# A change to a kernel

A Trainium2 kernel in Tile for eight cores. Each change is traced through the code before it is run; then its result is given, and at the end why.

## The inputs

From the reference program:

~~~python
D_MODEL = 2048
BATCH = 1
SEQ = 256
DEPTH = 2
N_A = DEPTH // 2
N_B = DEPTH - N_A
DIFF_HEADS = 16
DIFF_HEAD_DIM = D_MODEL // DIFF_HEADS // 2
DIFF_V_DIM = 2 * DIFF_HEAD_DIM
SB_HEADS = 16
SB_HEAD_DIM = D_MODEL // SB_HEADS
D_FF = -(-8 * D_MODEL // (3 * 256)) * 256
N_BUCKETS = 32
MAX_DISTANCE = 128
Q_BLOCK = 128
RMS_EPS = 1e-5
kernel_name = "yoco_diff_stickbreaking_trunk"
_drawn_inputs = setup_float32
def setup_float32(seed: int = 0) -> dict:
    key = jax.random.key(0)
    ks = jax.random.split(key, 20)
    D, F = D_MODEL, D_FF
    f32 = jnp.float32
    def w(k, shape, fan_in):
        return jax.random.normal(k, shape, f32) * (fan_in ** -0.5)
    def gain(k, shape):
        return 1.0 + 0.02 * jax.random.normal(k, shape, f32)
    return {
        "x": jax.random.normal(ks[0], (BATCH, SEQ, D), f32),
        "rel_bias": 0.5 * jax.random.normal(ks[1], (N_BUCKETS, DIFF_HEADS), f32),
        "attn_norm_g": gain(ks[2], (DEPTH, D)),
        "ffn_norm_g": gain(ks[3], (DEPTH, D)),
        "diff_w_qkv": w(ks[4], (N_A, D, 3 * D), D),
        "diff_w_o": w(ks[5], (N_A, D, D), D),
        "diff_lambda_q1": 0.1 * jax.random.normal(ks[6], (N_A, DIFF_HEAD_DIM), f32),
        "diff_lambda_k1": 0.1 * jax.random.normal(ks[7], (N_A, DIFF_HEAD_DIM), f32),
        "diff_lambda_q2": 0.1 * jax.random.normal(ks[8], (N_A, DIFF_HEAD_DIM), f32),
        "diff_lambda_k2": 0.1 * jax.random.normal(ks[9], (N_A, DIFF_HEAD_DIM), f32),
        "diff_subln_g": gain(ks[10], (N_A, DIFF_V_DIM)),
        "kv_norm_g": gain(ks[11], (D,)),
        "sb_w_kv": w(ks[12], (D, 2 * D), D),
        "sb_w_q": w(ks[13], (N_B, D, D), D),
        "sb_w_o": w(ks[14], (N_B, D, D), D),
        "ffn_w_gate": w(ks[15], (DEPTH, D, F), D),
        "ffn_w_up": w(ks[16], (DEPTH, D, F), D),
        "ffn_w_down": w(ks[17], (DEPTH, F, D), F),
        "final_norm_g": gain(ks[18], (D,)),
    }
def setup_float32(seed=0):
    import zlib
    import numpy as np
    out = dict(_drawn_inputs(seed))
    spreads = {}
    factors = {'ffn_norm_g': 3.427,
     'diff_lambda_q1': 2.866,
     'diff_lambda_k2': 8.0,
     'diff_subln_g': 3.328,
     'kv_norm_g': 18.65,
     'final_norm_g': 8.072}
    for name, (base, spread) in spreads.items():
        noise = np.random.default_rng([zlib.crc32(name.encode()), seed]).standard_normal(out[name].shape)
        drawn = base * np.exp(spread * noise) if base else spread * noise
        out[name] = __import__('jax').numpy.asarray(drawn.astype(out[name].dtype))
    for name, factor in factors.items():
        out[name] = (out[name] * factor).astype(out[name].dtype)
    return out
def setup_inputs():
    return {k: jnp.asarray(v).astype(jnp.bfloat16) for k, v in setup_float32(0).items()}
~~~

## The kernel

This version passes the check below.

~~~python
import math
import ml_dtypes
import numpy as np
import concourse.bass as bass
from concourse import mybir
AF = mybir.ActivationFunctionType
OP = mybir.AluOpType
AX = mybir.AxisListType
F32 = mybir.dt.float32
BF = mybir.dt.bfloat16
FH = mybir.dt.float16
ET = mybir.EngineType
MESH = ("core_a", "core_b", "hbm")
GROUPS = [list(range(8))]
EPS = 1e-5
SC = 2.0 ** -5
BIG = -1.0e30
N_BUCKETS = 32
MAX_DISTANCE = 128
def input_shard_spec():
    col3 = (None, None, MESH)
    return {
        "rel_bias": (None, MESH),
        "ffn_norm_g": (None, MESH),
        "final_norm_g": (MESH,),
        "diff_w_o": col3,
        "sb_w_q": col3,
        "sb_w_o": col3,
        "ffn_w_gate": col3,
        "ffn_w_up": col3,
    }
def _bucket(n):
    max_exact = N_BUCKETS // 2
    n = np.maximum(n, 0)
    nf = np.maximum(n, 1).astype(np.float32)
    large = max_exact + (
        np.log(nf / np.float32(max_exact)).astype(np.float32)
        / np.float32(math.log(MAX_DISTANCE / max_exact))
        * np.float32(N_BUCKETS - max_exact)
    ).astype(np.int32)
    large = np.minimum(large, N_BUCKETS - 1)
    return np.where(n < max_exact, n, large)
def _bias_table():
    rel = 255 - np.arange(384)
    tab = np.zeros((33, 384), np.float32)
    b = _bucket(rel)
    for i in range(384):
        if rel[i] >= 0:
            tab[b[i], i] = 1.0
        else:
            tab[32, i] = BIG
    return tab
def kernel(tc, ins, outs):
    nc = tc.nc
    x = ins["x"]
    out = outs[0]
    pid = nc.sync.partition_id()
    tabs = np.zeros((128, 3, 128), np.float32)
    tabs[:, 0, :] = np.eye(128)
    tabs[:, 1, :] = np.eye(128)[::-1]
    qi = np.arange(128)
    tabs[:, 2, :] = np.where(qi[None, :] < qi[:, None], 0.0, BIG)
    tabs_d = nc.inline_tensor(tabs.astype(ml_dtypes.bfloat16), name="tabs")
    bias_d = nc.inline_tensor(_bias_table().astype(ml_dtypes.bfloat16), name="bias_onehot")
    prev_dma = []
    window = [790000]
    def wload(dst, src):
        d = nc.sync.dma_start(out=dst, in_=src)
        ahead = 0
        for p, size in reversed(prev_dma):
            if ahead >= window[0]:
                tc.add_manual_dep(
                    d.ins,
                    p.ins.name,
                    mybir.DependencyInfo(mybir.DependencyClass.Sync, mybir.DependencyReason.DATA),
                    reason="bounded prefetch",
                )
                break
            ahead += size
        prev_dma.append((d, 2 * int(np.prod(dst.shape))))
        return d
    with (
        tc.tile_pool(name="const", bufs=1) as cp,
        tc.tile_pool(name="weights", bufs=1) as wp,
        tc.tile_pool(name="gather", bufs=1) as gp,
        tc.tile_pool(name="work", bufs=2) as kp,
        tc.tile_pool(name="dram", bufs=1, space=bass.MemoryType.DRAM) as dp,
        tc.tile_pool(name="psum", bufs=1, space=bass.MemoryType.PSUM) as pp,
        tc.manual_schedule(engines={ET.PE, ET.SP, ET.DVE, ET.Activation, ET.Pool}),
    ):
        og = [gp.tile([128, 8, 256], FH, name=f"og{t}") for t in range(2)]
        hg = [gp.tile([128, 8, 128], F32, name=f"hg{t}") for t in range(2)]
        stats = [gp.tile([128, 3, 8], F32, name=f"stats{t}") for t in range(2)]
        ag = [[gp.tile([128, 8, n, 128], FH, name=f"ag{i}{t}") for i, n in enumerate((2, 2, 2))] for t in range(2)]
        fg = [gp.tile([128, 8, 129], F32, name=f"fg{t}") for t in range(2)]
        parts = [ag[t][0][:].rearrange("p r n f -> p r (n f)") for t in range(2)]
        kvg = [fg[t][:, :, 0:128] for t in range(2)]
        early = wp.tile([128, 6, 2048], BF, name="early", tag="wd")
        xn = [early[:, t] for t in range(2)]
        xT = early[:, 2:4].rearrange("p a n -> p (a n)").bitcast(FH).rearrange("p (j n) -> p j n", j=16)
        junk = early[:, 4]
        shared = [b[:] for t in range(2) for b in (og[t], hg[t], stats[t], *ag[t], fg[t])]
        def load_xn(t):
            for hf in range(2):
                C = slice(hf * 1024, hf * 1024 + 1024)
                wload(xn[t][:, C], x[0, t * 128:(t + 1) * 128, C])
        tabs_b = cp.tile([128, 3, 128], BF, name="tabs_b")
        bias_b = cp.tile([33, 384], BF, name="bias_b")
        nc.scalar.dma_start(out=bias_b[:], in_=bias_d[:])
        load_xn(0)
        grow = cp.tile([32, 128], BF, name="grow")
        grow2 = cp.tile([64, 128], BF, name="grow2")
        rb = cp.tile([33, 2], BF, name="rb")
        warm = cp.tile([128, 128], BF, name="warm")
        nc.vector.memset(warm[:], 1.0)
        nc.vector.memset(rb[:], 1.0)
        nc.vector.memset(grow[:], 0.0)
        nc.gpsimd.memset(grow2[:], 0.0)
        ag_ = ins["attn_norm_g"]
        fg_ = ins["ffn_norm_g"]
        nc.scalar.dma_start(out=rb[0:32, :], in_=ins["rel_bias"][:, :])
        nc.scalar.dma_start(out=tabs_b[:], in_=tabs_d[:])
        nc.scalar.dma_start(out=grow[0:16, :], in_=ag_[0].rearrange("(a b) -> a b", b=128))
        w_qkv = ins["diff_w_qkv"][0].rearrange("(j p) n -> p j n", p=128)
        wqkv0 = [wp.tile([128, 16, 256], BF, name=f"wqkv0_{i}") for i in range(3)]
        def load_cols(w, src, off, n):
            st = 16 // n
            for q in range(n):
                js = slice(q * st, (q + 1) * st)
                wload(w[:, js, :], src[:, js, off])
        def load_qkv(i):
            load_cols(wqkv0[i], w_qkv, bass.ds(pid * 256 + 2048 * i, 256), 2)
        xs = cp.tile([128, 2, 256], BF, name="xs")
        lamv = cp.tile([128, 4, 64], BF, name="lamv")
        gfin = cp.tile([128, 256], BF, name="gfin")
        load_qkv(1)
        load_qkv(0)
        load_qkv(2)
        load_xn(1)
        wload(xs[:], x[0].rearrange("(t p) n -> p t n", p=128)[:, :, bass.ds(pid * 256, 256)])
        for i, n in enumerate(("q1", "k1", "q2", "k2")):
            nc.gpsimd.dma_start(out=lamv[:, i, :], in_=ins[f"diff_lambda_{n}"][:, :].to_broadcast([128, 64]))
        def late_loads():
            rows = lambda ap: ap.rearrange("(a b) -> a b", b=128)
            nc.gpsimd.dma_start(out=grow2[0:2, :], in_=rows(fg_[0]))
            nc.gpsimd.dma_start(out=grow2[2:4, :], in_=rows(fg_[1]))
            nc.gpsimd.dma_start(out=grow2[4:5, :], in_=ins["diff_subln_g"][:, :])
            nc.gpsimd.dma_start(out=grow2[5:21, :], in_=rows(ins["kv_norm_g"][:]))
            nc.gpsimd.dma_start(out=grow2[21:37, :], in_=rows(ag_[1]))
            nc.gpsimd.dma_start(
                out=gfin[:], in_=ins["final_norm_g"][:].rearrange("(a b) -> a b", a=1).to_broadcast([128, 256])
            )
        full = slice(0, 256)
        def load_o(src, name, tag):
            w = wp.tile([128, 16, 256], BF, name=name, tag=tag)
            load_cols(w, src[0].rearrange("(j p) n -> p j n", p=128), full, 4)
            return w
        wg1 = wp.tile([128, 16, 768], BF, name="wg1")
        wg2 = wp.tile([128, 16, 640], BF, name="wg2")
        def load_gu(layer):
            g = ins["ffn_w_gate"][layer].rearrange("(j p) n -> p j n", p=128)
            u = ins["ffn_w_up"][layer].rearrange("(j p) n -> p j n", p=128)
            for w, d0, src, lo, hi, n in (
                (wg2, 0, u, 0, 256, 4),
                (wg1, 0, g, 0, 320, 4),
                (wg2, 256, g, 320, 704, 8),
                (wg1, 320, u, 256, 704, 8),
            ):
                load_cols(w[:, :, d0:d0 + hi - lo], src, slice(lo, hi), n)
        def load_down0():
            d = ins["ffn_w_down"][0]
            for lo, hi, i in ((0, 256, 0), (320, 448, 2), (448, 704, 3)):
                n = (hi - lo) // 128
                for k in range(n):
                    wload(wdl[:, i + k, :], d[bass.ds(pid * 704 + lo + 128 * k, 128), :])
            wload(wdl[0:64, 5, :], d[bass.ds(pid * 704 + 256, 64), :])
        def load_down1():
            d = ins["ffn_w_down"][1].rearrange("(r f) n -> r f n", r=8)
            mine = bass.ds(pid * 256, 256)
            for r in range(8):
                wload(wd[:, r, 0:2], d[r, 0:256, mine].rearrange("(i p) n -> p i n", p=128))
                wload(wd[:, r, 2:5], d[r, 320:704, mine].rearrange("(i p) n -> p i n", p=128))
            dx = ins["ffn_w_down"][1].rearrange("(s e f) n -> e f s n", e=2, f=704)
            for e in range(2):
                wload(wdx[e * 64:(e + 1) * 64], dx[e, 256:320, :, mine])
        wo0 = load_o(ins["diff_w_o"], "wo0", "wo0")
        load_gu(0)
        def load_l1():
            w_kv = ins["sb_w_kv"][:, :].rearrange("(j p) n -> p j n", p=128)
            wk1 = wp.tile([128, 16, 256], BF, name="wk1", tag="wqkv0_1")
            wv1 = wp.tile([128, 16, 256], BF, name="wv1", tag="wqkv0_2")
            load_cols(wk1, w_kv, bass.ds(pid * 256, 256), 4)
            wq1 = load_o(ins["sb_w_q"], "wq1", "wqkv0_0")
            load_cols(wv1, w_kv, bass.ds(pid * 256 + 2048, 256), 4)
            return wk1, wv1, wq1
        identb, flipb, maskb = tabs_b[:, 0, :], tabs_b[:, 1, :], tabs_b[:, 2, :]
        identf_t = cp.tile([128, 128], F32, name="identf")
        identf = identf_t[:]
        idsc = cp.tile([128, 128], F32, name="idsc")
        identh_t = cp.tile([128, 128], FH, name="identh")
        identh = identh_t[:]
        onesb = cp.tile([128, 1], BF, name="onesb")
        nc.vector.memset(onesb[:], 1.0)
        mhalf = cp.tile([128, 4], F32, name="mhalf")
        nc.vector.memset(mhalf[:], -0.5)
        zer = cp.tile([128, 256], F32, name="zer")
        nc.gpsimd.memset(zer[:], 0.0)
        hv, sq, rgs = [None, None], [None, None], [None, None]
        qz = cp.tile([128, 2, 2, 2, 128], FH, name="qz")
        nc.vector.memset(qz[:], 0.0)
        actl = [cp.tile([128, 6, 128], FH, name=f"actl{t}") for t in range(2)]
        asx = [cp.tile([128, 2, 128], FH, name=f"asx{t}") for t in range(2)]
        for t in range(2):
            nc.gpsimd.memset(asx[t][:], 0.0)
            nc.gpsimd.memset(actl[t][64:128, 5, :], 0.0)
        kT = cp.tile([128, 2, 256], FH, name="kT")
        vN = [cp.tile([128, 256], FH, name=f"vN{t}") for t in range(2)]
        kT1 = cp.tile([128, 2, 256], FH, name="kT1")
        qT1 = cp.tile([128, 2, 256], FH, name="qT1")
        vN1 = [cp.tile([128, 256], FH, name=f"vN1{t}") for t in range(2)]
        gcol = cp.tile([128, 64], F32, name="gcol")
        hank = cp.tile([128, 2, 256], BF, name="hank")
        nlam = cp.tile([128, 1], F32, name="nlam")
        def mmt():
            return pp.tile([128, 512], F32, name="mm", tag="mm", bufs=3)
        def tpt(dt, n):
            return pp.tile([128, n], dt, name="tp", tag="tp", bufs=2)
        def sct():
            return pp.tile([128, 512], F32, name="sc", tag="sc", bufs=2)
        def avt():
            return av_bank[:, 0:256]
        av_bank = pp.tile([128, 512], F32, name="av_bank")
        wmp = av_bank[:, 256:384]
        def setup_small():
            ps = tpt(BF, 32)
            nc.tensor.transpose(ps[:], grow[:], identb[0:32, 0:32])
            nc.vector.tensor_scalar_mul(gcol[:, 0:16], ps[:, 0:16], SC)
        def setup_g2():
            ps = tpt(BF, 64)
            nc.tensor.transpose(ps[:], grow2[:], identb[0:64, 0:64])
            nc.scalar.activation(gcol[:, 16:20], ps[:, 0:4], AF.Copy, scale=SC)
            nc.scalar.activation(gcol[:, 20:21], ps[:, 4:5], AF.Copy, scale=0.8)
            nc.scalar.copy(gcol[:, 21:53], ps[:, 5:37])
        def setup_bias():
            ps = mmt()
            nc.tensor.matmul(ps[0:2, 0:384], lhsT=rb[:], rhs=bias_b[:], start=True, stop=True)
            cb = cp.tile([2, 384], BF, name="cb")
            nc.vector.tensor_copy(cb[:], ps[0:2, 0:384])
            for m in range(2):
                row = cb[m:m + 1, 0:256]
                src = bass.AP(tensor=row.tensor, offset=row.offset, ap=[list(row.ap[0]), [1, 128], [1, 256]])
                nc.gpsimd.dma_start(out=hank[:, m, :], in_=src)
        def warmup(n):
            for _ in range(n):
                nc.tensor.matmul(wmp, lhsT=warm[:], rhs=warm[:], start=True, stop=True)
        def setup_lam():
            lp = cp.tile([128, 2, 64], F32, name="lp")
            nc.gpsimd.tensor_tensor(lp[:, 0, :], lamv[:, 0, :], lamv[:, 1, :], op=OP.mult)
            nc.gpsimd.tensor_tensor(lp[:, 1, :], lamv[:, 2, :], lamv[:, 3, :], op=OP.mult)
            ls = cp.tile([128, 2], F32, name="ls")
            for i in range(2):
                nc.scalar.activation(lp[:, i, :], lp[:, i, :], AF.Copy, accum_out=ls[:, i:i + 1])
            le = cp.tile([128, 2], F32, name="le")
            nc.scalar.activation(le[:], ls[:], AF.Exp)
            lam_init = 0.8 - 0.6 * math.exp(-0.3 * 0)
            nc.gpsimd.tensor_tensor(nlam[:], le[:, 1:2], le[:, 0:1], op=OP.subtract)
            nc.gpsimd.tensor_scalar(nlam[:], nlam[:], -lam_init, None, op0=OP.add)
        def rsqrt(ss, eps, name, n=1):
            r = kp.tile([128, n], F32, name=f"r{name}", tag=f"r{name}")
            if eps is not None:
                nc.gpsimd.tensor_scalar(ss, ss, eps, None, op0=OP.add)
            nc.gpsimd.tensor_tensor(r[:], ss, mhalf[:, 0:n], op=OP.pow)
            return r
        def bcast(r, name):
            ps = tpt(F32, 128)
            nc.tensor.matmul(ps[:], lhsT=r[:, 0:1].to_broadcast([128, 128]), rhs=identf, start=True, stop=True)
            rbc = kp.tile([128, 128], F32, name=f"rbc{name}", tag="rbc", bufs=4)
            nc.scalar.copy(rbc[:], ps[:])
            return rbc
        def bc2(ap, n):
            return ap.unsqueeze(1).to_broadcast([ap.shape[0], n, ap.shape[1]])
        def pair(ap):
            return ap.rearrange("p (a b) -> p a b", a=2)
        class Link:
            def __init__(self, cc):
                self.cc, self.n = cc, 0
            def send(self, dst, src, pat="R p f -> S p R f"):
                sem = self.cc.sems[self.n]
                self.n += 1
                inc = self.cc.remote_dma_broadcast_einops(dst, src, remote_sem=sem, repeat=pat)
                self.cc.wait_inc(sem, inc, acquire=[dst])
            def exchange(self, dst, src):
                sem = self.cc.sems[self.n]
                self.n += 1
                inc = self.cc.remote_dma_broadcast_einops(dst, src, remote_sem=sem, rearrange="R p S f -> S p R f")
                self.cc.wait_inc(sem, inc, acquire=[dst])
        link = [None]
        def send(*a):
            link[0].send(*a)
        def proj_T(w, rhs_of, ps, n=1, mid=None):
            st = 16 // n
            for q in range(n):
                for m in range(2):
                    for j in range(q * st, (q + 1) * st):
                        nc.tensor.matmul(
                            ps[:, m * 128:(m + 1) * 128],
                            lhsT=w[:, j, m * 128:(m + 1) * 128],
                            rhs=rhs_of(j),
                            start=j == 0 and m == 0,
                            stop=j == 15 and m == 1,
                        )
                    if mid and m == 0 and q == n - 1:
                        mid()
        def proj_N(w, lhs_of, ps, mid=None):
            for j in range(16):
                if mid and j == 8:
                    mid()
                nc.tensor.matmul(ps[:, 0:256], lhsT=lhs_of(j), rhs=w[:, j, :], start=j == 0, stop=j == 15)
        rx, rxb = [None, None], [None, None]
        def xpose(t, groups, on_act=()):
            T = slice(t * 128, (t + 1) * 128)
            for q in groups:
                ps = tpt(BF, 512)
                for i in range(4):
                    j = q * 4 + i
                    nc.tensor.transpose(ps[:, i * 128:(i + 1) * 128], xn[t][:, j * 128:(j + 1) * 128], identb)
                if q in on_act:
                    for i in range(4):
                        j = q * 4 + i
                        nc.scalar.activation(
                            xT[:, j, T], ps[:, i * 128:(i + 1) * 128], AF.Copy, scale=gcol[:, j:j + 1]
                        )
                else:
                    nc.vector.tensor_tensor(
                        xT[:, q * 4:q * 4 + 4, T],
                        ps[:].rearrange("p (a b) -> p a b", a=4),
                        gcol[:, q * 4:q * 4 + 4].unsqueeze(2).to_broadcast([128, 4, 128]),
                        op=OP.mult,
                    )
                if t == 0 and q < 3:
                    warmup(2)
        def xstat(t):
            ss = kp.tile([128, 2], F32, name="ssx")
            sc = 2048.0 ** -0.5 / 32.0
            nc.scalar.activation(junk[:, 0:1024], xn[t][:, 0:1024], AF.Square, scale=sc, accum_out=ss[:, 0:1])
            if t == 0:
                nc.scalar.activation(junk[:, 1024:], xn[t][:, 1024:], AF.Square, scale=sc, accum_out=ss[:, 1:2])
            else:
                nc.vector.tensor_tensor_reduce(
                    junk[:, 1024:2048], xn[t][:, 1024:2048], xn[t][:, 1024:2048], sc * sc, 0.0,
                    OP.mult, OP.add, ss[:, 1:2],
                )
            s1 = kp.tile([128, 1], F32, name="ssx1")
            nc.gpsimd.tensor_scalar(s1[:], ss[:, 0:1], ss[:, 1:2], EPS / 1024.0, op0=OP.add, op1=OP.add)
            rx[t] = rsqrt(s1[:], None, f"x{t}")
        def resid():
            for t in range(2):
                ps = tpt(BF, 256)
                for c in range(2):
                    nc.tensor.transpose(ps[:, c * 128:(c + 1) * 128], xs[:, t, c * 128:(c + 1) * 128], identb)
                hv[t] = kp.tile([128, 2, 128], F32, name=f"hTx{t}", tag=f"hT{t}", bufs=2)
                nc.scalar.copy(hv[t][:], pair(ps[:]))
        def gained(t, g0):
            rg = kp.tile([128, 2, 128], F32, name=f"rg{t}", tag=f"rg{t}", bufs=1)
            for c in range(2):
                nc.scalar.activation(rg[:, c, :], hv[t][:, c, :], AF.Copy, scale=gcol[:, g0 + c:g0 + c + 1])
            rgs[t] = rg
        kq = {}
        def k0_mm(t, mid=None):
            kq["k"] = mmt()
            proj_T(wqkv0[1], lambda j: xT[:, j, t * 128:(t + 1) * 128], kq["k"], 2 - t, mid)
        def k0_out(t):
            rxb[t] = bcast(rx[t], f"x{t}")
            nc.vector.tensor_tensor(
                kT[:, :, t * 128:(t + 1) * 128], pair(kq["k"][:, 0:256]), bc2(rxb[t][:], 2), op=OP.mult
            )
        def q0_mm(t, mid=None):
            kq["q"] = mmt()
            proj_T(wqkv0[0], lambda j: xT[:, j, t * 128:(t + 1) * 128], kq["q"], 2 - t, mid)
        def q0_out(t):
            ps = kq["q"]
            for s in range(2):
                P = slice(64 * s, 64 * s + 64)
                nc.vector.scalar_tensor_tensor(
                    qz[P, t, :, s, :], pair(ps[P, 0:256]), 0.125, bc2(rxb[t][P, :], 2), op0=OP.mult, op1=OP.mult
                )
        def v0(t):
            ps = mmt()
            proj_N(wqkv0[2], lambda j: xT[:, j, t * 128:(t + 1) * 128], ps)
            nc.scalar.activation(vN[t][:], ps[:, 0:256], AF.Copy, scale=rx[t][:])
        a_sb = [[None, None], [None, None]]
        pend = {}
        def scores0_a(t):
            n = 128 * (t + 1)
            vs, es = [], []
            for m in range(2):
                ps = sct()
                v = ps[:].rearrange("p (s k) -> p s k", s=2)[:, :, 0:n]
                vs.append(v)
                for s in range(2):
                    nc.tensor.matmul(v[:, s, :], lhsT=flipb, rhs=hank[:, m, 256 - n:256], start=True, stop=False)
                    nc.tensor.matmul(v[:, s, :], lhsT=qz[:, t, m, s, :], rhs=kT[:, m, 0:n], start=False, stop=True)
                nmx = kp.tile([128, 2], F32, name="nmx")
                nc.vector.reduce_max(nmx[:], v, axis=AX.X, negate=True)
                e = kp.tile([128, 2, 256], F32, name="esm")
                sm = kp.tile([128, 2], F32, name="sm")
                for s in range(2):
                    nc.scalar.activation(
                        e[:, s, 0:n], v[:, s, :], AF.Exp, bias=nmx[:, s:s + 1], accum_out=sm[:, s:s + 1]
                    )
                es.append((e, sm))
            pend["s", t] = es
        def scores0_b(t):
            n = 128 * (t + 1)
            es = kp.tile([128, 2], F32, name="eps_s")
            for m in range(2):
                e, sm = pend["s", t][m]
                rs = kp.tile([128, 2], F32, name="rs")
                nc.vector.reciprocal(rs[:, 0:1], sm[:, 1:2])
                nc.vector.scalar_tensor_tensor(
                    rs[:, 1:2], rs[:, 0:1], sm[:, 0:1], nlam[:], op0=OP.mult, op1=OP.mult
                )
                a = kp.tile([128, 256], FH, name="a_sb", tag="a_sb", bufs=4)
                nc.vector.scalar_tensor_tensor(
                    a[:, 0:n], e[:, 1, 0:n], rs[:, 1:2], e[:, 0, 0:n], op0=OP.mult, op1=OP.add
                )
                nc.gpsimd.tensor_scalar(
                    es[:, m:m + 1], sm[:, 0:1], sm[:, 0:1], EPS, op0=OP.mult, op1=OP.mult
                )
                a_sb[t][m] = a
            pend["e", t] = es
        def transpose_a(t, m):
            aT = kp.tile([128, 2, 128], FH, name="aT", tag="aT", bufs=3)
            ps = tpt(FH, 256)
            for kb in range(t + 1):
                nc.tensor.transpose(
                    ps[:, kb * 128:(kb + 1) * 128], a_sb[t][m][:, kb * 128:(kb + 1) * 128], identh
                )
            nc.scalar.copy(aT[:, 0:t + 1, :], ps[:, 0:128 * (t + 1)].rearrange("p (a b) -> p a b", b=128))
            return aT
        def av0_t(t, fill=0):
            aTs = pend["aT", t] = []
            for m in range(2):
                aTs.append(transpose_a(t, m))
                warmup(fill)
        def av0_m(t):
            aTs = pend["aT", t]
            ps = avt()
            ss = kp.tile([128, 2], F32, name="sso")
            junk = kp.tile([128, 2, 128], BF, name="junko")
            for m in range(2):
                M = slice(m * 128, (m + 1) * 128)
                for kb in range(t + 1):
                    nc.tensor.matmul(
                        ps[:, M], lhsT=aTs[m][:, kb, :], rhs=vN[kb][:, M], start=kb == 0, stop=kb == t
                    )
                nc.scalar.activation(junk[:, m, :], ps[:, M], AF.Square, scale=128.0 ** -0.5, accum_out=ss[:, m:m + 1])
            nc.gpsimd.tensor_tensor(ss[:], ss[:], pend["e", t][:], op=OP.add)
            pend["o", t] = (ps, rsqrt(ss[:], None, f"o{t}", n=2))
        def av0_b(t):
            ps, r = pend["o", t]
            on = kp.tile([128, 256], FH, name="on")
            pt = tpt(FH, 256)
            for m in range(2):
                M = slice(m * 128, (m + 1) * 128)
                nc.vector.tensor_scalar_mul(on[:, M], ps[:, M], r[:, m:m + 1])
                nc.tensor.transpose(pt[:, M], on[:, M], identh)
            osend = kp.tile([128, 256], FH, name="osend", tag="osend")
            nc.scalar.activation(osend[:], pt[:], AF.Copy, scale=gcol[:, 20:21])
            send(og[t][:], osend[:])
        def square_h(hT):
            sq = kp.tile([128, 2, 128], BF, name="sq")
            nc.scalar.activation(sq[:], hT[:], AF.Square, scale=2048.0 ** -0.5 / 32.0)
            return sq
        def send_stat(t, i, sq):
            st = tpt(F32, 4)
            for c in range(2):
                nc.tensor.matmul(st[:, 0:1], lhsT=sq[:, c, :], rhs=onesb[:], start=c == 0, stop=c == 1)
            sm = kp.tile([128, 1], F32, name="stat", tag="stat", bufs=3)
            nc.scalar.copy(sm[:], st[:, 0:1])
            send(stats[t][:, i, :], sm[:], "R p o -> S p (R o)")
        def recv_r(hs, name):
            ss = kp.tile([128, 1], F32, name="ssr")
            j8 = kp.tile([128, 8], F32, name="j8")
            nc.scalar.activation(j8[:], hs, AF.Copy, bias=EPS / 8192.0, accum_out=ss[:])
            return rsqrt(ss[:], None, name)
        def hcol(g, j):
            return g[:, j // 2, (j % 2) * 64:(j % 2) * 64 + 64].bitcast(FH)
        def new_msg(t):
            m = kp.tile([128, 128], F32, name=f"msg{t}", tag=f"msg{t}")
            return m, m[:].bitcast(FH)
        def oproj(t, w, g0, name, mid=None):
            ps = mmt()
            proj_T(w, lambda j: og[t][:, j // 2, (j % 2) * 128:(j % 2) * 128 + 128], ps, 1, mid)
            mw, msg = new_msg(t)
            for c in range(2):
                C = slice(c * 128, (c + 1) * 128)
                nc.vector.scalar_tensor_tensor(
                    msg[:, C], ps[:, C], gcol[:, g0 + c:g0 + c + 1], rgs[t][:, c, :], op0=OP.mult, op1=OP.add
                )
            send(hg[t][:], mw[:])
            hT = kp.tile([128, 2, 128], F32, name=f"hT{name}", tag=f"hT{t}", bufs=2)
            nc.vector.tensor_tensor(hT[:], pair(ps[:, 0:256]), hv[t][:], op=OP.add)
            hv[t] = hT
            sq[t] = square_h(hT)
        def ffn_in(t, si, pb, st, hooks={}):
            ps = mmt()
            if pb == 0:
                slots = [wg1[:, :, 0:128], wg1[:, :, 128:256], wg2[:, :, 0:128], wg2[:, :, 128:256]]
            elif pb == 1:
                slots = [wg2[:, :, 256:384], wg1[:, :, 384:512], wg1[:, :, 256:384]]
            else:
                slots = [wg2[:, :, 384:512], wg2[:, :, 512:640], wg1[:, :, 512:640], wg1[:, :, 640:768]]
            for i, sl in enumerate(slots):
                for j in range(16):
                    nc.tensor.matmul(
                        ps[:, i * 128:(i + 1) * 128], lhsT=sl[:, j], rhs=hcol(hg[t], j), start=j == 0, stop=j == 15
                    )
                if i in hooks:
                    hooks[i]()
                if pb == 0 and i == 3:
                    st["rbc"] = bcast(recv_r(stats[t][:, si, :], f"f{t}"), f"f{t}")
            rbc = st["rbc"]
            p3 = ps[:].rearrange("p (s b) -> p s b", b=128)
            def swiglu(items):
                v = []
                for g, u, dst, P, n, tg in items:
                    z = kp.tile([128, 2, 128], F32, name="z" + tg, tag="za")
                    th = kp.tile([128, 2, 128], F32, name="th" + tg, tag="tha")
                    uu = kp.tile([128, 2, 128], F32, name="uu" + tg, tag="uua")
                    v.append((z[0:P, 0:n, :], th[0:P, 0:n, :], uu[0:P, 0:n, :]))
                    nc.vector.tensor_tensor(v[-1][0], g, bc2(rbc[0:P, :], n), op=OP.mult)
                    nc.scalar.activation(v[-1][1], v[-1][0], AF.Tanh, scale=0.5)
                for (g, u, dst, P, n, tg), (zz, tt, uv) in zip(items, v):
                    ub = rbc[0:P, :] if P == 128 else rbc[64:128, :]
                    nc.vector.scalar_tensor_tensor(uv, u, 0.5 * SC, bc2(ub, n), op0=OP.mult, op1=OP.mult)
                for (g, u, dst, P, n, tg), (zz, tt, uv) in zip(items, v):
                    nc.vector.scalar_tensor_tensor(zz, tt, 1.0, zz, op0=OP.add, op1=OP.mult)
                for (g, u, dst, P, n, tg), (zz, tt, uv) in zip(items, v):
                    nc.vector.tensor_tensor(dst, zz, uv, op=OP.mult)
            pat = "R p i f -> S p R i f"
            if si == 0:
                a = actl[t]
                if pb != 1:
                    i = 0 if pb == 0 else 3
                    swiglu([(p3[:, 0:2, :], p3[:, 2:4, :], a[:, i:i + 2, :], 128, 2, "a")])
                else:
                    swiglu([
                        (p3[:, 0:1, :], p3[:, 1:2, :], a[:, 2:3, :], 128, 1, "b"),
                        (p3[0:64, 2:3, :], p3[64:128, 2:3, :], a[0:64, 5:6, :], 64, 1, "c"),
                    ])
            elif pb != 1:
                asend = kp.tile([128, 2, 128], FH, name="asend", tag="asend", bufs=2)
                swiglu([(p3[:, 0:2, :], p3[:, 2:4, :], asend[:], 128, 2, "a")])
                send(ag[t][pb][:], asend[:], pat)
            else:
                asend = asx[t]
                swiglu([
                    (p3[:, 0:1, :], p3[:, 1:2, :], asend[:, 0:1, :], 128, 1, "b"),
                    (p3[0:64, 2:3, :], p3[64:128, 2:3, :], asend[0:64, 1:2, :], 64, 1, "c"),
                ])
                send(ag[t][1][:], asend[:], pat)
        def tail_shift(t):
            v = ag[t][1][:, :, 1, :].rearrange("p (s e) f -> p s e f", e=2)
            nc.vector.tensor_copy(v[64:128, :, 0, :], v[0:64, :, 1, :])
        def act_tiles(t):
            for pb, lst in ((0, (0, 1)), (1, (2,)), (2, (3, 4))):
                for r in range(8):
                    for n, i in enumerate(lst):
                        yield ag[t][pb][:, r, n, :], wd[:, r, i, :]
                if pb == 1:
                    for s in range(4):
                        yield ag[t][1][:, 2 * s, 1, :], wdx[:, s, :]
        def scaled(t):
            hs = kp.tile([128, 256], F32, name=f"hs{t}", tag=f"rg{t}", bufs=1)
            nc.scalar.activation(hs[:], hv[t][:].rearrange("p a b -> p (a b)"), AF.Copy, scale=SC)
            rgs[t] = hs
        def down_rows(t, hook=None):
            part = og[t]
            flat = part[:].rearrange("p s f -> p (s f)")
            for h in range(2):
                if h and hook:
                    hook()
                pss = [mmt(), mmt()]
                for ki, ks in enumerate(((0, 1, 2, 5), (3, 4))):
                    for b in range(2):
                        for q in range(4):
                            f = 8 * h + 4 * b + q
                            for i in ks:
                                nc.tensor.matmul(
                                    pss[b][:, q * 128:(q + 1) * 128],
                                    lhsT=wdl[:, i, f * 128:(f + 1) * 128],
                                    rhs=actl[t][:, i, :],
                                    start=q == 0 and i == 0,
                                    stop=q == 3 and i == 4,
                                )
                        if ki:
                            B = slice((2 * h + b) * 512, (2 * h + b + 1) * 512)
                            if b:
                                nc.vector.tensor_copy(flat[:, B], pss[b][:])
                            else:
                                nc.scalar.copy(flat[:, B], pss[b][:])
            link[0].exchange(parts[t], part[:])
        def reduce_h(t, name):
            p = parts[t]
            s1 = kp.tile([128, 4, 256], FH, name="red1", bufs=1)
            nc.vector.tensor_tensor(s1[:], p[:, 0:4, :], p[:, 4:8, :], op=OP.add)
            s2 = kp.tile([128, 2, 256], FH, name="red2", bufs=1)
            nc.vector.tensor_tensor(s2[:], s1[:, 0:2, :], s1[:, 2:4, :], op=OP.add)
            s3 = kp.tile([128, 256], F32, name="red3", bufs=1)
            nc.vector.tensor_tensor(s3[:], s2[:, 0, :], s2[:, 1, :], op=OP.add)
            mw, msg = new_msg(t)
            nc.vector.tensor_tensor(msg, s3[:], rgs[t][:], op=OP.add)
            send(kvg[t], mw[:])
            return lambda: reduced(t, name, s3)
        def reduced(t, name, s3):
            h2 = kp.tile([128, 2, 128], F32, name=f"hT{name}", tag=f"hT{t}", bufs=2)
            nc.vector.scalar_tensor_tensor(h2[:], pair(s3[:]), 1.0 / SC, hv[t][:], op0=OP.mult, op1=OP.add)
            hv[t] = h2
            sq[t] = square_h(h2)
        def gain_w(w, g0, js):
            for j in js:
                if j % 3 != 2:
                    nc.vector.tensor_scalar_mul(w[:, j, :].bitcast(FH), w[:, j, :], gcol[:, g0 + j:g0 + j + 1])
                else:
                    nc.scalar.activation(
                        w[:, j, :].bitcast(FH), w[:, j, :], AF.Copy, scale=gcol[:, g0 + j:g0 + j + 1]
                    )
        st1 = [{}, {}]
        def k1_mm(t, mid=None):
            st1[t]["k"] = mmt()
            proj_T(wk1.bitcast(FH), lambda j: hcol(kvg[t], j), st1[t]["k"], 1, mid)
        def q1_mm(t, mid=None):
            st1[t]["q"] = mmt()
            proj_T(wq1.bitcast(FH), lambda j: hcol(kvg[t], j), st1[t]["q"], 1, mid)
        def kq1_r(t):
            st1[t]["r"] = recv_r(stats[t][:, 1, :], f"a{t}")
        def kq1_bc(t):
            st1[t]["rbc"] = bcast(st1[t]["r"], f"a{t}")
        def k1_out(t):
            T = slice(t * 128, (t + 1) * 128)
            rbc = st1[t]["rbc"]
            nc.vector.tensor_tensor(kT1[:, :, T], pair(st1[t]["k"][:, 0:256]), bc2(rbc[:], 2), op=OP.mult)
        def q1_out(t):
            T = slice(t * 128, (t + 1) * 128)
            rbc = st1[t]["rbc"]
            nc.vector.scalar_tensor_tensor(
                qT1[:, :, T], pair(st1[t]["q"][:, 0:256]), 128 ** -0.5, bc2(rbc[:], 2), op0=OP.mult, op1=OP.mult
            )
        def v1(t, mid=None):
            ps = mmt()
            proj_N(wv1.bitcast(FH), lambda j: hcol(kvg[t], j), ps, mid)
            nc.scalar.activation(vN1[t][:], ps[:, 0:256], AF.Copy, scale=st1[t]["r"][:])
        def scores1(t):
            n = 128 * (t + 1)
            oms = []
            for m in range(2):
                ps = sct()
                nc.tensor.matmul(
                    ps[:, 0:n], lhsT=qT1[:, m, t * 128:(t + 1) * 128], rhs=kT1[:, m, 0:n], start=True, stop=False
                )
                nc.tensor.matmul(ps[:, n - 128:n], lhsT=identb, rhs=maskb, start=False, stop=True)
                om = kp.tile([128, 256], F32, name="om", tag="esm")
                nc.scalar.activation(om[:, 0:n], ps[:, 0:n], AF.Sigmoid, scale=-1.0)
                oms.append(om)
            for m in range(2):
                om = oms[m]
                cum = kp.tile([128, 257], F32, name="cum")
                nc.gpsimd.memset(cum[:, n:n + 1], 1.0)
                nc.vector.tensor_tensor_scan(
                    cum[:, 0:n][:, ::-1], om[:, 0:n][:, ::-1], zer[:, 0:n], 1.0, op0=OP.mult, op1=OP.add
                )
                a = kp.tile([128, 256], FH, name="a_sb", tag="a_sb", bufs=4)
                nc.vector.tensor_tensor(a[:, 0:n], cum[:, 1:n + 1], cum[:, 0:n], op=OP.subtract)
                a_sb[t][m] = a
        def av1_t(t):
            pend["aT1", t] = [transpose_a(t, m) for m in range(2)]
        def av1_m(t):
            aTs = pend["aT1", t]
            ps = avt()
            for m in range(2):
                M = slice(m * 128, (m + 1) * 128)
                for kb in range(t + 1):
                    nc.tensor.matmul(
                        ps[:, M], lhsT=vN1[kb][:, M], rhs=aTs[m][:, kb, :], start=kb == 0, stop=kb == t
                    )
            osend = kp.tile([128, 256], FH, name="osend", tag="osend")
            nc.scalar.copy(osend[:], ps[:])
            send(og[t][:], osend[:])
        def down_final(t):
            ps = mmt()
            for c in range(2):
                nc.tensor.matmul(
                    ps[:, c * 128:(c + 1) * 128], lhsT=hv[t][:, c, :], rhs=idsc[:], start=c == 0, stop=False
                )
            for k, (a, ww) in enumerate(act_tiles(t)):
                nc.tensor.matmul(ps[:, 0:256], lhsT=a, rhs=ww, start=False, stop=k == 43)
            msg_w = kp.tile([128, 129], F32, name="msgf", tag="msgf")
            msg = msg_w[:].bitcast(FH)
            junk = kp.tile([128, 256], BF, name="junkf", tag="tha")
            nc.scalar.activation(
                junk[:], ps[:, 0:256], AF.Square, scale=2048.0 ** -0.5 / 32.0 / SC, accum_out=msg_w[:, 128:129]
            )
            nc.vector.tensor_tensor(msg[:, 0:256], ps[:, 0:256], gfin[:], op=OP.mult)
            send(fg[t][:], msg_w[:])
        def finish(t):
            r = recv_r(fg[t][:, :, 128:129].rearrange("p r o -> p (r o)"), f"z{t}")
            of = og[t][:].bitcast(BF)
            for i in range(2):
                R = slice(4 * i, 4 * i + 4)
                nc.vector.tensor_scalar_mul(of[:, R, :], fg[t][:, R, 0:128].bitcast(FH), r[:])
                nc.sync.dma_start(
                    out=out[0, t * 128:(t + 1) * 128, i * 1024:(i + 1) * 1024].rearrange("p (r f) -> p r f", r=4),
                    in_=of[:, R, :],
                )
        with tc.collective(replica_groups=GROUPS, shared_outs=shared, sems=26) as cc:
            link[0] = Link(cc)
            warmup(34)
            setup_bias()
            nc.gpsimd.tensor_copy(identf, identb)
            nc.gpsimd.tensor_copy(identh, identb)
            setup_small()
            warmup(4)
            xstat(0)
            xpose(0, range(4))
            setup_lam()
            k0_mm(0)
            k0_out(0)
            late_loads()
            nc.gpsimd.tensor_scalar(idsc[:], identb, SC, None, op0=OP.mult)
            q0_mm(0)
            q0_out(0)
            scores0_a(0)
            scores0_b(0)
            v0(0)
            setup_g2()
            xpose(1, (0, 1))
            warmup(6)
            av0_t(0, 4)
            av0_m(0)
            xpose(1, (2, 3), (3,))
            k0_mm(1, lambda: av0_b(0))
            xstat(1)
            q0_mm(1)
            k0_out(1)
            q0_out(1)
            resid()
            gained(0, 16)
            warmup(4)
            oproj(0, wo0, 16, "a1")
            scores0_a(1)
            v0(1)
            scores0_b(1)
            wdl = wp.tile([128, 6, 2048], BF, name="wdl", tag="wd")
            load_down0()
            window[0] = 400000
            wk1, wv1, wq1 = load_l1()
            send_stat(0, 0, sq[0])
            gained(1, 16)
            st = [{}, {}]
            ffn_in(0, 0, 0, st[0], {0: lambda: av0_t(1), 2: lambda: av0_m(1)})
            nc.gpsimd.memset(wdl[64:128, 5, :], 0.0)
            ffn_in(0, 0, 1, st[0], {1: lambda: av0_b(1)})
            ffn_in(0, 0, 2, st[0])
            oproj(1, wo0, 16, "b1")
            wo1 = load_o(ins["sb_w_o"], "wo1", "wo0")
            scaled(0)
            scaled(1)
            down_rows(0, lambda: send_stat(1, 0, sq[1]))
            gain_w(wk1, 21, range(0, 16))
            ffn_in(1, 0, 0, st[1])
            reduce_h(0, "a2")()
            gain_w(wq1, 37, range(0, 16))
            ffn_in(1, 0, 1, st[1])
            gain_w(wv1, 21, range(0, 16))
            ffn_in(1, 0, 2, st[1], {0: lambda: send_stat(0, 1, sq[0])})
            load_gu(1)
            gained(0, 18)
            nc.scalar.activation(mhalf[:, 2:3], mhalf[:, 0:1], AF.Sigmoid)
            down_rows(1, lambda: (kq1_r(0), kq1_bc(0)))
            wd = wp.tile([128, 8, 5, 256], BF, name="wd", tag="wd")
            wdx = wp.tile([128, 4, 256], BF, name="wdx")
            load_down1()
            k1_mm(0)
            k1_out(0)
            q1_mm(0)
            more = reduce_h(1, "b2")
            q1_out(0)
            more()
            v1(0, lambda: scores1(0))
            send_stat(1, 1, sq[1])
            k1_mm(1, lambda: av1_t(0))
            kq1_r(1)
            av1_m(0)
            gained(1, 18)
            q1_mm(1)
            kq1_bc(1)
            k1_out(1)
            q1_out(1)
            v1(1, lambda: oproj(0, wo1, 18, "a3"))
            scores1(1)
            st = [{}, {}]
            ffn_in(0, 2, 0, st[0], {0: lambda: (av1_t(1), send_stat(0, 2, sq[0])), 1: lambda: av1_m(1)})
            ffn_in(0, 2, 1, st[0], {2: lambda: oproj(1, wo1, 18, "b3")})
            send_stat(1, 2, sq[1])
            ffn_in(0, 2, 2, st[0])
            ffn_in(1, 2, 0, st[1])
            ffn_in(1, 2, 1, st[1])
            tail_shift(0)
            ffn_in(1, 2, 2, st[1])
            down_final(0)
            tail_shift(1)
            down_final(1)
            finish(0)
            finish(1)
~~~

## The check

Each version is built for the chip and then run in the instruction-level simulator with its race detector on. The run must end, and the outputs must be finite and agree with the reference within bounds. A version can fail by a data race, a semaphore race, a deadlock, NaN or inf, wrong values, a read of memory that it has not written, or a refusal by the build. The simulator fills memory that was never written with NaN and refuses most reads of bytes that still belong to an earlier tile. Tile gives a tile its slot at its first write; tiles of one tag take their slots in the order in which the code first writes them, while other ready work may be reordered; a deadlock over slots is found when the kernel is built.

## Change 1, to the kernel above

~~~diff
--- before.py
+++ after.py
@@ -174,7 +174,8 @@
                 for k in range(n):
                     wload(wdl[:, i + k, :], d[bass.ds(pid * 704 + lo + 128 * k, 128), :])
             wload(wdl[0:64, 5, :], d[bass.ds(pid * 704 + 256, 64), :])
-        def load_down1():
+        def load_down1(after):
+            prev_dma.append((after, window[0]))
             d = ins["ffn_w_down"][1].rearrange("(r f) n -> r f n", r=8)
             mine = bass.ds(pid * 256, 256)
             for r in range(8):
@@ -503,7 +504,8 @@
             nc.vector.tensor_tensor(hT[:], pair(ps[:, 0:256]), hv[t][:], op=OP.add)
             hv[t] = hT
             sq[t] = square_h(hT)
-        def ffn_in(t, si, pb, st, hooks={}):
+        last_mm = [None]
+        def ffn_in(t, si, pb, st, hooks={}, defer=False):
             ps = mmt()
             if pb == 0:
                 slots = [wg1[:, :, 0:128], wg1[:, :, 128:256], wg2[:, :, 0:128], wg2[:, :, 128:256]]
@@ -513,13 +515,19 @@
                 slots = [wg2[:, :, 384:512], wg2[:, :, 512:640], wg1[:, :, 512:640], wg1[:, :, 640:768]]
             for i, sl in enumerate(slots):
                 for j in range(16):
-                    nc.tensor.matmul(
+                    last_mm[0] = nc.tensor.matmul(
                         ps[:, i * 128:(i + 1) * 128], lhsT=sl[:, j], rhs=hcol(hg[t], j), start=j == 0, stop=j == 15
                     )
                 if i in hooks:
                     hooks[i]()
-                if pb == 0 and i == 3:
-                    st["rbc"] = bcast(recv_r(stats[t][:, si, :], f"f{t}"), f"f{t}")
+                if pb == 0 and i == 3 and not defer:
+                    ffn_r(t, si, st)
+            if defer:
+                return lambda: (ffn_r(t, si, st), ffn_act(t, si, pb, st, ps))
+            ffn_act(t, si, pb, st, ps)
+        def ffn_r(t, si, st):
+            st["rbc"] = bcast(recv_r(stats[t][:, si, :], f"f{t}"), f"f{t}")
+        def ffn_act(t, si, pb, st, ps):
             rbc = st["rbc"]
             p3 = ps[:].rearrange("p (s b) -> p s b", b=128)
             def swiglu(items):
@@ -758,9 +766,9 @@
             send_stat(0, 0, sq[0])
             gained(1, 16)
             st = [{}, {}]
-            ffn_in(0, 0, 0, st[0], {0: lambda: av0_t(1), 2: lambda: av0_m(1)})
+            post = ffn_in(0, 0, 0, st[0], {0: lambda: av0_t(1), 2: lambda: av0_m(1)}, True)
             nc.gpsimd.memset(wdl[64:128, 5, :], 0.0)
-            ffn_in(0, 0, 1, st[0], {1: lambda: av0_b(1)})
+            ffn_in(0, 0, 1, st[0], {0: post, 1: lambda: av0_b(1)})
             ffn_in(0, 0, 2, st[0])
             oproj(1, wo0, 16, "b1")
             wo1 = load_o(ins["sb_w_o"], "wo1", "wo0")
@@ -771,39 +779,42 @@
             ffn_in(1, 0, 0, st[1])
             reduce_h(0, "a2")()
             gain_w(wq1, 37, range(0, 16))
-            ffn_in(1, 0, 1, st[1])
-            gain_w(wv1, 21, range(0, 16))
-            ffn_in(1, 0, 2, st[1], {0: lambda: send_stat(0, 1, sq[0])})
+            ffn_in(1, 0, 1, st[1], {2: lambda: send_stat(0, 1, sq[0])})
+            ffn_in(1, 0, 2, st[1])
             load_gu(1)
             gained(0, 18)
             nc.scalar.activation(mhalf[:, 2:3], mhalf[:, 0:1], AF.Sigmoid)
+            gain_w(wv1, 21, range(0, 12))
             down_rows(1, lambda: (kq1_r(0), kq1_bc(0)))
-            wd = wp.tile([128, 8, 5, 256], BF, name="wd", tag="wd")
-            wdx = wp.tile([128, 4, 256], BF, name="wdx")
-            load_down1()
+            gain_w(wv1, 21, range(12, 16))
             k1_mm(0)
             k1_out(0)
             q1_mm(0)
+            q1_out(0)
             more = reduce_h(1, "b2")
-            q1_out(0)
+            v1(0, lambda: scores1(0))
             more()
-            v1(0, lambda: scores1(0))
+            warmup(8)
+            av1_t(0)
             send_stat(1, 1, sq[1])
-            k1_mm(1, lambda: av1_t(0))
-            kq1_r(1)
             av1_m(0)
             gained(1, 18)
-            q1_mm(1)
+            k1_mm(1)
+            kq1_r(1)
+            oproj(0, wo1, 18, "a3")
             kq1_bc(1)
             k1_out(1)
+            q1_mm(1)
             q1_out(1)
-            v1(1, lambda: oproj(0, wo1, 18, "a3"))
+            v1(1)
             scores1(1)
             st = [{}, {}]
-            ffn_in(0, 2, 0, st[0], {0: lambda: (av1_t(1), send_stat(0, 2, sq[0])), 1: lambda: av1_m(1)})
+            ffn_in(0, 2, 0, st[0], {0: lambda: (send_stat(0, 2, sq[0]), av1_t(1)), 1: lambda: av1_m(1)})
+            wd = wp.tile([128, 8, 5, 256], BF, name="wd", tag="wd")
+            wdx = wp.tile([128, 4, 256], BF, name="wdx")
+            load_down1(last_mm[0])
             ffn_in(0, 2, 1, st[0], {2: lambda: oproj(1, wo1, 18, "b3")})
-            send_stat(1, 2, sq[1])
-            ffn_in(0, 2, 2, st[0])
+            ffn_in(0, 2, 2, st[0], {2: lambda: send_stat(1, 2, sq[1])})
             ffn_in(1, 2, 0, st[1])
             ffn_in(1, 2, 1, st[1])
             tail_shift(0)
~~~

### Trace

1. Hunks in order.
- `load_down1(after)`: appends `(after, window[0])` to `prev_dma`, so a matmul enters the prefetch list.
- `ffn_in`: gains `defer`, records `last_mm[0]`, and splits its tail into `ffn_r` and `ffn_act` (tags mm, tp, rbc, za/tha/uua).
- Layer 0: `post` runs in hook 0 of `ffn_in(0,0,1)`; the Pool memset of `wdl[64:128,5]` now precedes it.
- `send_stat(0,1)` moves into hook 2 of `ffn_in(1,0,1)`; `gain_w(wv1)` is split 0–11 and 12–15 around `down_rows(1)`.
- `wd`, `wdx` and `load_down1` move behind `ffn_in(0,2,0)` (tag wd).
- `q1_out(0)` comes before `reduce_h(1)`; `more()` comes after `v1(0)`. `warmup(8)` is added (av bank). `av1_t(0)`, `k1_mm(1)`, `oproj(0,"a3")` and `q1_mm(1)` are reordered.
- In layer 1, `send_stat(0,2)` swaps with `av1_t(1)`; `send_stat(1,2)` goes into hook 2 of `ffn_in(0,2,2)`.

2. `wload` with the new entry. The window is 400000. DMA 1: reversed list meets `after` at ahead 0, adds 400000, and the next entry (the last `load_gu(1)` DMA) gets the dependency. DMA 1 is 128·2·256·2 = 131072 bytes, DMA 2 is 196608. DMA 2 and DMA 3 pass `after` with ahead 131072 and 327680, so they also depend on that `load_gu` DMA. DMA 4: 131072, 327680, 458752, then `after` at 458752 >= 400000: it depends on the matmul. DMA 5: 196608, 327680, 524288, then it depends on DMA 1. So the first three are not held by the matmul. Is that a hazard? Their destination is `wd`, and the slot release of `wdl` protects it, not this gate. The gate only paces. Every target is earlier in program order, so no cycle arises. The entry is read as `p.ins.name`; whether a matmul's handle carries `.ins` as a DMA's does is not in the printed lines, but `add_manual_dep` takes an instruction of any engine.

3. Slot of tag wd: `early`, `wdl`, `wd`, in that order of first write. The last accessors of `wdl` are the matmuls of `down_rows(1)`, far earlier than the new `load_down1`. `wd` is read only in `down_final` through `act_tiles`, and rows 0:2 and 2:5 for r=0..7 plus both halves of `wdx` are loaded before it in program order. SP then holds only `finish` among the printed DMAs. Closed; the names `wd` and `wdx` are bound before `load_down1` runs.

4. Deferred tail. `post` captures ps A of `ffn_in(0,0,0)`. `ffn_in(0,0,1)` takes mm slot B, issues 16 matmuls, then runs `post`: `ffn_r` sets `st["rbc"]`, then `ffn_act` reads A. Then `ffn_act` of pb 1 reads `st["rbc"]`, already set. The third mm slot goes to `ffn_in(0,0,2)`, and A is reused first by `oproj(1)`, after `post`. Is the bank of A read while PE writes it? B is another bank (mm 3, tp 2, sc 2, av 1: eight banks), and no PE write to A falls between. Stat column 0 was sent by `send_stat(0,0)` before. Temporaries za/tha/uua keep their order, pb 0 before pb 1. Fine.

5. The Pool memset of `wdl[64:128,5]` waits for release of `early`; the last readers (`v0(1)`) are earlier. `load_down0` writes partitions 0:64 of that index, disjoint. The following Pool `rsqrt` of `ffn_r` does not feed the memset. No cycle.

6. rbc has 4 slots: x0, x1, f0, f1, then a0 over x0, a1 over x1, the next f0 over f0. f0 is last read in `ffn_in(0,0,2)`. The order of `bcast` calls is unchanged. tag sq, 2 slots: a1, b1, a2, b2, a3, b3. b2 (in `more()`) reuses b1, read in `down_rows(0)`; a3 reuses a2, read in hook 2 of `ffn_in(1,0,1)`; b3 reuses b2, read by `send_stat(1,1)`. All readers precede the next writer.

7. Hook indices: pb 1 has slots 0..2, so hook 2 exists; pb 2 has 0..3. `sq[0]` is set by `reduce_h(0,"a2")()` before `ffn_in(1,0,1)`. `sq[1]` from `oproj(1,"b3")` is set in hook 2 of `ffn_in(0,2,1)`, before `ffn_in(0,2,2)`. The statistic (1,2) is read in `ffn_in(1,2,0)`, later. Closed.

8. `gain_w(wv1)`: 0–11 and 12–15 cover all sixteen exactly once; both precede `v1(0)`, whose `bitcast(FH)` reads them. The `j % 3` choice goes by j, so each column block is still scaled once.

9. Middle section, mm: K0, Q0, V0, K1, O(a3), Q1, V1. Q1 reuses V0's slot (copied to `vN1[0]`), V1 reuses O(a3)'s, whose last reader, the `hT` add in `oproj(0)`, comes before. `scores1(0)` in `v1(0)` needs `kT1` and `qT1` of t=0, both written. `av1_t(0)` needs `a_sb[0]`, set in that hook. aT, 3 slots: `av1_t(1)` reuses slots last read by `av0_m(1)` and `av1_m(0)`, both earlier. `gained(1,18)` needs `hv[1]` from `more()` and reuses rg1, whose hs1 was read in `reduce_h(1)`. `oproj(0)` has `rgs[0]` from `gained(0,18)` and og0 sent in `av1_m(0)`.

10. `warmup(8)` writes columns 256:384 of `av_bank` with start=True. The Trainium skill's PSUM page says such a matmul clears the written bits of the whole bank in the quadrants it writes. Is a group open there? `av0_m(1)` is finished and read by `av0_b(1)`; `av1_m(0)` comes after the warmup and starts its own groups. As to a bank collision, the bank's last engine reader is far earlier and the tile's dependencies order the pair. Closed.

11. Semaphores: og0, hg0, st00, og1, hg1, st10, p0, kvg0, st01, p1, kvg1, st11, og0, hg0, st02, og1, ag00, hg1, ag01, st12, ag02, ag10, ag11, ag12, fg0, fg1 makes 26, equal to `sems=26`. Each send has its own semaphore and every core runs the same order, so no wait can be met by another send's increment.

12. Remote overwrites. Second og0: a peer sends it after receiving every core's kvg0, which each core sends after receiving all p0 parts; so this core's read of og0 as exchange source is over. og1 follows likewise through kvg1 and p1. hg0 and hg1: a peer needs p0/p1 from here, sent after `ffn_in(t,0,*)` read them. ag00 into `parts[0]`: the local `reduce_h(0)` read precedes kvg0. ag10 into `parts[1]`: `reduce_h(1)` reads before its kvg1 send. fg0 over kvg0: k1, q1 and v1 of t=0 all feed the og0 send. fg1 over kvg1: the t=1 trio feeds the og1 send. No reorder cuts a chain.

13. Weighing: no fault follows from the printed lines. The riskiest access is the late write of `wd` over `wdl`, closed by the slot release after `down_rows(1)`; next is the deferred read of ps A, closed by three mm slots. The remaining doubt is the matmul handle in `prev_dma`. A pass is forecast.

Verdict before the run: it passes the check (chance of passing: 90 in 100).

### Result

The version passed the check.

## Why change 1 passed

A near version read memory that it had not written, or went out of bounds:

~~~text
concourse.bass_interp.WorkerFailure: Worker process crashed during simulation: 1 (exit code 1), 5 (exit code 1), 6 (exit code 1), 7 (exit code 1), 8 (exit code 1)
Worker 1 raised RuntimeError: Attempt to read data for sbuf tensor stats1_120 (id: 11) accessed memory that's uninitialized
(The other workers' errors are in this exception's `raised`, and on stderr.)
~~~

From that version to this one:

~~~diff
--- before.py
+++ after.py
@@ -797,9 +797,9 @@
             warmup(8)
             av1_t(0)
-            kq1_r(1)
+            send_stat(1, 1, sq[1])
             av1_m(0)
-            send_stat(1, 1, sq[1])
             gained(1, 18)
             k1_mm(1)
+            kq1_r(1)
             oproj(0, wo1, 18, "a3")
             kq1_bc(1)
~~~

The place most easily broken is the middle section, where the statistic of half 1 is sent and then read. `send_stat(1, 1, sq[1])` broadcasts into `stats[1][:, 1, :]` and, through `wait_inc(sem, inc, acquire=[dst])`, declares the arrival. That call executes nothing by itself: accesses of `dst` that the core makes later wait for the count. `kq1_r(1)` reads the same column in `recv_r(stats[t][:, 1, :], ...)`. In the passing version the send stands after `av1_t(0)`, and `kq1_r(1)` comes after `k1_mm(1)`, so the read is a later access and waits.

The near version had `kq1_r(1)` in the place of the send, with `send_stat(1, 1, sq[1])` only after `av1_m(0)`. The read then preceded the acquire that would have held it, and nothing had written column 1 of `stats[1]`. The message says just this: "sbuf tensor stats1_120 (id: 11) accessed memory that's uninitialized". It names the tensor, not the column; column 1 follows from the differing lines, since column 0 is sent earlier, in the hook of `down_rows(0, ...)`. The deciding rule, that an acquire holds a read of its buffer only if it is declared before that read, comes from the code's `acquire=[dst]` and the settled meaning of `wait_inc`.

On a chip. No chip run of this version is shown, and a pass in the simulator leaves that open.

The trace in hindsight. The forecast was right, but the deciding order went unexamined: step 9 walks the middle section without placing `send_stat(1,1)` before `kq1_r(1)`, and step 4 checks only column 0. Step 11 lists st11 before og0, which places the send among the sends but says nothing of where the read stands.

Step 3's "SP then holds only `finish` among the printed DMAs" is true of the time after `load_down1`, whose own 18 loads on SP come before it.

Step 12's "No reorder cuts a chain" holds for the buffers it lists but leaves out `stats`; each column there is written once.

Step 2 rested on a guess about the matmul's handle; the result settles that the build accepts it. Step 2's window arithmetic recounts correctly, as do the 26 semaphores of step 11.

To carry over. When sends and reads of an exchanged buffer are reordered, check for each column that the send declaring `acquire=[dst]` stands before the first read in program order, not merely that both are present.
